# A change to a kernel

A Trainium2 kernel in Tile. Each change is traced through the code before it is run; then its result is given, and at the end why.

## The inputs

From the reference program:

~~~python
D_MODEL = 2048
BATCH = 1
SEQ = 256
DEPTH = 1
GLA_WIDTH = D_MODEL // 2
ATT_WIDTH = D_MODEL - GLA_WIDTH
MIX_WIDTH = GLA_WIDTH + ATT_WIDTH
GLA_HEADS = 4
GLA_DV = GLA_WIDTH // GLA_HEADS
GLA_DK = GLA_DV // 2
GLA_QK = GLA_HEADS * GLA_DK
GLA_GATE_RANK = 16
GLA_GATE_TAU = 16.0
GLA_CHUNK = 64
ATT_HD = 128
ATT_HEADS = ATT_WIDTH // ATT_HD
DIL_CONFIGS = ((128, 1), (512, 4), (2048, 16))
ATT_BLOCK = 128
ROPE_THETA = 10000.0
D_FF = 5632
FFN_RESIDUAL_WEIGHT = 0.5
EPS = 1e-6
IN_SIZES = (GLA_QK, GLA_QK, GLA_WIDTH, GLA_GATE_RANK, GLA_WIDTH, ATT_WIDTH, ATT_WIDTH, ATT_WIDTH)
D_IN = sum(IN_SIZES)
kernel_name = "hymba_gla_dilated_macaron_layer"
_drawn_inputs = setup_inputs
def setup_inputs(seed: int = 0) -> dict:
    key = jax.random.key(seed)
    ks = jax.random.split(key, 20)
    f32 = jnp.float32
    def w(k_, shape, fan_in):
        return jax.random.normal(k_, shape, f32) * (fan_in ** -0.5)
    def gain(k_, n):
        return 1.0 + 0.02 * jax.random.normal(k_, (DEPTH, n), f32)
    return {
        "x": jax.random.normal(ks[0], (BATCH, SEQ, D_MODEL), f32),
        "ffn1_norm": gain(ks[1], D_MODEL),
        "ffn1_w_gate": w(ks[2], (DEPTH, D_MODEL, D_FF), D_MODEL),
        "ffn1_w_up": w(ks[3], (DEPTH, D_MODEL, D_FF), D_MODEL),
        "ffn1_w_down": w(ks[4], (DEPTH, D_FF, D_MODEL), D_FF),
        "mix_norm": gain(ks[5], D_MODEL),
        "w_in": w(ks[6], (DEPTH, D_MODEL, D_IN), D_MODEL),
        "gla_gate_up": w(ks[7], (DEPTH, GLA_GATE_RANK, GLA_QK), GLA_GATE_RANK),
        "gla_gate_bias": 0.1 * jax.random.normal(ks[8], (DEPTH, GLA_QK), f32),
        "gla_out_norm": gain(ks[9], GLA_DV),
        "att_q_norm": gain(ks[10], ATT_HD),
        "att_k_norm": gain(ks[11], ATT_HD),
        "w_out": w(ks[12], (DEPTH, MIX_WIDTH, D_MODEL), MIX_WIDTH),
        "ffn2_norm": gain(ks[13], D_MODEL),
        "ffn2_w_gate": w(ks[14], (DEPTH, D_MODEL, D_FF), D_MODEL),
        "ffn2_w_up": w(ks[15], (DEPTH, D_MODEL, D_FF), D_MODEL),
        "ffn2_w_down": w(ks[16], (DEPTH, D_FF, D_MODEL), D_FF),
    }
def setup_inputs(seed=0):
    import zlib
    import numpy as np
    out = dict(_drawn_inputs(seed))
    spreads = {}
    factors = {'ffn1_norm': 5.268,
     'mix_norm': 3.346,
     'gla_gate_bias': 3.629,
     'gla_out_norm': 7.094,
     'att_q_norm': 8.0,
     'att_k_norm': 8.0,
     'ffn2_norm': 7.601}
    for name, (base, spread) in spreads.items():
        noise = np.random.default_rng([zlib.crc32(name.encode()), seed]).standard_normal(out[name].shape)
        drawn = base * np.exp(spread * noise) if base else spread * noise
        out[name] = __import__('jax').numpy.asarray(drawn.astype(out[name].dtype))
    for name, factor in factors.items():
        out[name] = (out[name] * factor).astype(out[name].dtype)
    return out
~~~

## The kernel

This version passes the check below.

~~~python
import concourse.bass as bass
import concourse.tile as tile
from concourse import mybir
F32 = mybir.dt.float32
F32R = mybir.dt.float32r
U32 = mybir.dt.uint32
AF = mybir.ActivationFunctionType
ALU = mybir.AluOpType
AX = mybir.AxisListType
P = 128
S = 256
D = 2048
FF = 5632
KT = D // P
FT = FF // P
NT = S // P
EPS = 1e-6
WBUF = 4
WARM = 7
GH, GDK, GDV, RANK = 4, 128, 256, 16
AH, HD = 8, 128
C_QG, C_KG, C_VG, C_GL, C_RG, C_QA, C_KA, C_VA = 0, 512, 1024, 2048, 2064, 3088, 4112, 5136
def layer_kernel(tc, x, ffn1_norm, ffn1_w_gate, ffn1_w_up, ffn1_w_down, mix_norm, w_in,
                 gla_gate_up, gla_gate_bias, gla_out_norm, att_q_norm, att_k_norm, w_out,
                 ffn2_norm, ffn2_w_gate, ffn2_w_up, ffn2_w_down, c_sq, c_rope, c_mask, out):
    nc = tc.nc
    x, out = x[0], out[0]
    PSUM = bass.MemoryType.PSUM
    from contextlib import ExitStack
    with ExitStack() as es:
        cst = es.enter_context(tc.tile_pool(name="cst", bufs=1))
        wp = es.enter_context(tc.tile_pool(name="wp", bufs=2))
        pacc = es.enter_context(tc.tile_pool(name="pacc", bufs=6, space=PSUM))
        ptp = es.enter_context(tc.tile_pool(name="ptp", bufs=2, space=PSUM))
        def acc_bank():
            return pacc.tile([P, 512], F32, name="acc", tag="acc")
        def t512(name):
            return cst.tile([P, 512], F32, name=name, tag="t512", bufs=4)
        def tp_bank():
            return ptp.tile([P, 512], F32, name="tp", tag="tp")
        xs = cst.tile([P, NT, D], F32, name="xs")
        hh = cst.tile([P, KT, S], F32R, name="hh")
        hl = cst.tile([P, KT, S], F32R, name="hl")
        ident = cst.tile([P, P], F32, name="ident")
        graw = cst.tile([KT, 3, P], F32, name="graw")
        gT = cst.tile([P, 3 * KT], F32, name="gT")
        mhalf = cst.tile([P, 8], F32, name="mhalf")
        ss = cst.tile([P, NT, 4], F32, name="ss")
        ssum = cst.tile([P, NT], F32, name="ssum")
        rt = cst.tile([P, NT], F32, name="rt")
        rq = cst.tile([P, NT], F32, name="rq")
        junk = cst.tile([P, 512], F32, name="junk")
        def load_x(c):
            for t in range(NT):
                eng = nc.scalar if t else nc.sync
                eng.dma_start(xs[:, t, c * 512:(c + 1) * 512], x[t * P:(t + 1) * P, c * 512:(c + 1) * 512])
        nc.vector.memset(mhalf, -0.5)
        warm = t512("warm")
        nc.vector.memset(warm, 0.0)
        wb = tp_bank()
        for _ in range(WARM):
            nc.tensor.matmul(wb[:, :P], lhsT=warm[:, :P], rhs=warm[:, :P], start=True, stop=True)
        nc.scalar.activation(junk[:, 0:8], mhalf, AF.Silu)
        load_x(0)
        nc.sync.dma_start(ident, c_sq[:, 0:P])
        def transpose(dst, src):
            n = src.shape[0]
            nc.tensor.transpose(dst, src, ident[:n, :n])
        def load_gain(i, g):
            rows = graw[:, i, :]
            nc.scalar.dma_start(rows, g[0].rearrange("(k p) -> k p", p=P))
            b = tp_bank()
            transpose(b[:, :KT], rows)
            nc.vector.tensor_copy(gT[:, i * KT:(i + 1) * KT], b[:, :KT])
        load_gain(0, ffn1_norm)
        def split(dst_h, dst_l, src):
            nc.scalar.activation(dst_h, src, AF.Copy)
            nc.vector.tensor_sub(dst_l, src, dst_h.bitcast(F32))
        def norm_block(t, c, gi):
            b = tp_bank()
            for j in range(4):
                transpose(b[:, j * P:(j + 1) * P], xs[:, t, (4 * c + j) * P:(4 * c + j + 1) * P])
            hf = t512("hf").rearrange("p (j q) -> p j q", j=4)
            g = gT[:, gi * KT + 4 * c:gi * KT + 4 * c + 4].unsqueeze(2).to_broadcast([P, 4, P])
            nc.vector.tensor_mul(hf, b.rearrange("p (j q) -> p j q", j=4), g)
            split(hh[:, 4 * c:4 * c + 4, t * P:(t + 1) * P], hl[:, 4 * c:4 * c + 4, t * P:(t + 1) * P], hf)
        def stat_block(t, c):
            nc.scalar.activation(junk, xs[:, t, c * 512:(c + 1) * 512], AF.Square, accum_out=ss[:, t, c:c + 1])
        def rsqrt(dst, src):
            nc.gpsimd.tensor_tensor(dst, src, mhalf[:, :src.shape[-1]], op=ALU.pow)
        def norm_finish(t):
            nc.vector.tensor_reduce(ssum[:, t:t + 1], ss[:, t, :], axis=AX.X, op=ALU.add)
            nc.vector.tensor_scalar(ssum[:, t:t + 1], ssum[:, t:t + 1], 1.0 / D, EPS, op0=ALU.mult, op1=ALU.add)
            rsqrt(rt[:, t:t + 1], ssum[:, t:t + 1])
        def pair_jobs(srcs, rows):
            return [(srcs, k, i % 2) for i, k in enumerate(rows)]
        def pair(w, c0):
            return [(w, c0), (w, c0 + 512)]
        KIN, KFF = range(KT), range(FT)
        KOUT = list(range(8, KT)) + list(range(8))
        jobs = []
        for wg, wu, wd in ((ffn1_w_gate[0], ffn1_w_up[0], ffn1_w_down[0]), (ffn2_w_gate[0], ffn2_w_up[0], ffn2_w_down[0])):
            for b in range(FF // 512):
                jobs += pair_jobs([(wg, b * 512), (wu, b * 512)], KIN)
            for c in (0, 1024):
                jobs += pair_jobs(pair(wd, c), KFF)
            if wg.tensor.name == ffn1_w_gate.tensor.name:
                for c in (C_QA, C_KA, C_VA):
                    jobs += pair_jobs(pair(w_in[0], c), KIN)
                jobs += ["low"]
                for c in (C_QG, C_VG, C_RG):
                    jobs += pair_jobs(pair(w_in[0], c), KIN)
                for c in (0, 1024):
                    jobs += pair_jobs(pair(w_out[0], c), KOUT)
        AHEAD = 2
        ready = []
        raws = [None]
        started = []
        def wtile(name):
            return wp.tile([P, 2, 512], F32R, name=name, tag=name, bufs=WBUF)
        def prepare():
            if not jobs:
                return
            job = jobs.pop(0)
            if job == "low":
                raw = wp.tile([P, KT, P], F32, name="raw", tag="raw", bufs=3)
                nc.sync.dma_start(raw, w_in[0, :, C_GL:C_GL + P].rearrange("(k p) f -> p k f", p=P))
                got = []
                for i in range(2):
                    wh, wl = (wtile(n).rearrange("p j f -> p (j f)").rearrange("p (k f) -> p k f", f=P) for n in ("wh", "wl"))
                    split(wh, wl, raw[:, 8 * i:8 * i + 8, :])
                    got.append((wh, wl))
                ready.extend(got)
                return
            srcs, k, i = job
            if i == 0:
                raw = raws[0] = wp.tile([P, 2, 2, 512], F32, name="raw", tag="raw", bufs=3)
                (w0, c0), (w1, c1) = srcs
                rows = slice(k * P, (k + 2) * P)
                if not started:
                    started.append(True)
                    for kk in range(2):
                        for j, (w, c) in enumerate(srcs):
                            nc.sync.dma_start(raw[:, kk, j, :], w[(k + kk) * P:(k + kk + 1) * P, c:c + 512])
                elif w0 is w1:
                    nc.sync.dma_start(raw.rearrange("p k j f -> p k (j f)"),
                                      w0[rows, c0:c0 + 1024].rearrange("(k p) f -> p k f", p=P))
                else:
                    for j, (w, c) in enumerate(srcs):
                        nc.sync.dma_start(raw[:, :, j, :], w[rows, c:c + 512].rearrange("(k p) f -> p k f", p=P))
            wh, wl = wtile("wh"), wtile("wl")
            split(wh, wl, raws[0][:, i])
            ready.append((wh, wl))
        def weights():
            while jobs and len(ready) <= AHEAD:
                prepare()
            return ready.pop(0)
        def products(ps, t, acts, ws, first, last, js=((0, 1),)):
            for jj in js:
                for i, ((ah, al, k), (wh, wl)) in enumerate(zip(acts, ws)):
                    sh = ah[:, k, t * P:(t + 1) * P]
                    sl = al[:, k, t * P:(t + 1) * P]
                    for j in jj:
                        nc.tensor.matmul(ps[j], lhsT=sh, rhs=wh[:, j, :], start=first and i == 0, stop=False)
                    for j in jj:
                        nc.tensor.matmul(ps[j], lhsT=sh, rhs=wl[:, j, :], start=False, stop=False)
                    for j in jj:
                        nc.tensor.matmul(ps[j], lhsT=sl, rhs=wh[:, j, :], start=False, stop=last and i == len(ws) - 1)
        later = []
        def run_later(n):
            for _ in range(min(n, len(later))):
                later.pop(0)()
        def column_pair(acts, evac, span=28, due=None, extra=None, final=False):
            ps = [None] * NT
            n = len(acts)
            total = done = 0
            i = 0
            while i < n:
                if i == due:
                    done += len(later)
                    run_later(len(later))
                if extra and i in extra:
                    extra[i]()
                g = WBUF if final and i == n - WBUF else 1
                ws = [weights() for _ in range(g)]
                for t in range(NT):
                    step = 2 * i + t
                    total = max(total, done + len(later))
                    go = max(-(-total * min(step + 1, span) // span) - done, 0)
                    done += min(go, len(later))
                    run_later(go)
                    if i == 0:
                        ps[t] = [acc_bank(), acc_bank()]
                    last = i + g == n
                    products(ps[t], t, acts[i:i + g], ws, i == 0, last, ((0,), (1,)) if g > 1 else ((0, 1),))
                    if last:
                        evac(t, ps[t])
                i += g
        hacts = [(hh, hl, k) for k in range(KT)]
        def ffn(name, done, extra=None, final=False):
            with tc.tile_pool(name=name, bufs=1, reuse_waits="tile") as fp:
                uh = fp.tile([P, FT, S], F32R, name="uh")
                ul = fp.tile([P, FT, S], F32R, name="ul")
                for b in range(FF // 512):
                    def evac(t, ps, b=b):
                        sg, u = t512("sg"), t512("u")
                        nc.scalar.activation(sg, ps[0], AF.Silu, scale=rt[:, t:t + 1])
                        nc.vector.scalar_tensor_tensor(u, ps[1], rt[:, t:t + 1], sg, op0=ALU.mult, op1=ALU.mult)
                        tb = tp_bank()
                        for j in range(4):
                            transpose(tb[:, j * P:(j + 1) * P], u[:, j * P:(j + 1) * P])
                        split(uh[:, 4 * b:4 * b + 4, t * P:(t + 1) * P], ul[:, 4 * b:4 * b + 4, t * P:(t + 1) * P],
                              tb.rearrange("p (j q) -> p j q", j=4))
                    if b:
                        column_pair(hacts, evac)
                    else:
                        column_pair(hacts, evac, span=16, due=14 if extra else 8, extra=extra)
                for cp in range(2):
                    def evac(t, ps, cp=cp):
                        for j in range(2):
                            c = 2 * cp + j
                            blk = xs[:, t, c * 512:(c + 1) * 512]
                            nc.vector.scalar_tensor_tensor(blk, ps[j], 0.5, blk, op0=ALU.mult, op1=ALU.add)
                            done(t, c, blk)
                    column_pair([(uh, ul, k) for k in range(FT)], evac, final=final and cp == 1)
        def first(c):
            if c < 3:
                load_x(c + 1)
            for t in range(NT):
                norm_block(t, c, 0)
                later.append(lambda t=t: stat_block(t, c))
                if c == 3:
                    later.append(lambda t=t: norm_finish(t))
            if c in (2, 3):
                load_gain(c - 1, (mix_norm, ffn2_norm)[c - 2])
        def renorm(t, c, gi):
            later.append(lambda: norm_block(t, c, gi))
            later.append(lambda: stat_block(t, c))
            if c == 3:
                later.append(lambda: norm_finish(t))
        ffn("ffn1", lambda t, c, blk: renorm(t, c, 1), {4 * c: (lambda c=c: first(c)) for c in range(4)})
        with tc.tile_pool(name="mix", bufs=1, reuse_waits="tile") as mp:
            oah = mp.tile([P, AH, S], F32R, name="oah")
            oal = mp.tile([P, AH, S], F32R, name="oal")
            tabs = mp.tile([P, 4, NT, P], F32, name="tabs", tag="tabs")
            bm = mp.tile([P, 3 * P], F32, name="bm")
            csq = mp.tile([P, 3, P], F32, name="csq")
            gup = mp.tile([RANK, 512], F32, name="gup")
            gon = mp.tile([P, GDV], F32, name="gon")
            dec = mp.tile([P, NT, 8], F32, name="dec")
            def big(name, dt=F32):
                return mp.tile([P, 2048], dt, name=name, tag="big", bufs=4)
            def small(name):
                return mp.tile([P, 8], F32, name=name, tag="small", bufs=8)
            gq = mp.tile([P, 2 * P], F32, name="gq", tag="sc", bufs=6)
            rope = mp.tile([P, 2 * P], F32, name="rope", tag="sc", bufs=6)
            rv = rope.rearrange("p (t f) -> p t f", t=NT)
            ld = nc.gpsimd.dma_start
            ld(rv, c_rope.rearrange("(t p) f -> p t f", p=P))
            ld(gq[:, 0:P], att_q_norm[0:1, :].to_broadcast([P, HD]))
            ld(gq[:, P:2 * P], att_k_norm[0:1, :].to_broadcast([P, HD]))
            ld(bm[:, 0:P], c_mask[0:P, 0:P])
            ld(bm[:, P:3 * P], c_mask[P:2 * P, :])
            ld(csq, c_sq[:, P:4 * P].rearrange("p (a q) -> p a q", a=3))
            ld(gup, gla_gate_up[0])
            ld(gon, gla_out_norm[0:1, :].to_broadcast([P, GDV]))
            def rotary_table(i, f):
                for hf in range(2):
                    h0, h1 = hf * 64, 64 - hf * 64
                    for tb, c0, g0, sg in ((0, 0, h0, f), (1, 64, h1, f if hf else -f)):
                        g = gq[:, i * P + g0:i * P + g0 + 64].unsqueeze(1).to_broadcast([P, NT, 64])
                        nc.vector.scalar_tensor_tensor(tabs[:, 2 * i + tb, :, h0:h0 + 64], rv[:, :, c0:c0 + 64], sg, g,
                                                       op0=ALU.mult, op1=ALU.mult)
            def query_scale():
                nc.vector.tensor_scalar(rq, rt, GDK ** -0.5, None, op0=ALU.mult)
            later.append(query_scale)
            later.append(lambda: rotary_table(0, HD ** -0.5))
            later.append(lambda: rotary_table(1, 1.0))
            def head_scale(src, n, w):
                sq, a, rs = small("sq"), small("a"), small("rs")
                for h in range(n):
                    nc.scalar.activation(junk[:, :w], src[:, h * w:(h + 1) * w], AF.Square, accum_out=sq[:, h:h + 1])
                nc.vector.tensor_scalar(a[:, :n], sq[:, :n], 1.0 / w, EPS, op0=ALU.mult, op1=ALU.add)
                rsqrt(rs[:, :n], a[:, :n])
                return rs
            def rotate(i, dst, t, half, xn):
                rs = head_scale(xn, 4, HD)
                m1, m2 = t512("m1"), t512("m2")
                v = lambda a: a.rearrange("p (h d) -> p h d", h=4)
                nc.vector.tensor_mul(v(xn), v(xn), rs[:, :4].unsqueeze(2).to_broadcast([P, 4, HD]))
                A = tabs[:, 2 * i, t, :].unsqueeze(1).to_broadcast([P, 4, HD])
                B = tabs[:, 2 * i + 1, t, :]
                nc.vector.tensor_mul(v(m1), v(xn), A)
                nc.vector.tensor_mul(v(m2)[:, :, 0:64], v(xn)[:, :, 64:128], B[:, 0:64].unsqueeze(1).to_broadcast([P, 4, 64]))
                nc.vector.tensor_mul(v(m2)[:, :, 64:128], v(xn)[:, :, 0:64], B[:, 64:128].unsqueeze(1).to_broadcast([P, 4, 64]))
                nc.vector.tensor_add(m1, m1, m2)
                tb = tp_bank()
                for h in range(4):
                    transpose(tb[:, h * P:(h + 1) * P], m1[:, h * P:(h + 1) * P])
                nc.scalar.activation(dst[:, 4 * half:4 * half + 4, t * P:(t + 1) * P], v(tb), AF.Copy)
            def store(dst, after=None):
                def f(t, ps):
                    for j in range(2):
                        blk = dst[:, t, j * 512:(j + 1) * 512]
                        nc.scalar.activation(blk, ps[j], AF.Copy, scale=rt[:, t:t + 1])
                        if after:
                            later.append(lambda blk=blk, j=j: after(t, j, blk))
                return f
            def tok(a):
                return a.rearrange("p (t f) -> p t f", t=NT)
            xq, qT = big("xq"), big("qT")
            qTv = qT.rearrange("p (h s) -> p h s", h=AH)
            column_pair(hacts, store(tok(xq), lambda t, j, b: rotate(0, qTv, t, j, b)), span=14, due=8)
            xk, kT = big("xk"), big("kT")
            kTv = kT.rearrange("p (h s) -> p h s", h=AH)
            column_pair(hacts, store(tok(xk), lambda t, j, b: rotate(1, kTv, t, j, b)))
            va = big("va")
            vav = tok(va)
            heads = {}
            def scores(h):
                b = tp_bank()
                for t in range(NT):
                    nc.tensor.matmul(b[:, t * P:t * P + (t + 1) * P], lhsT=qTv[:, h, t * P:(t + 1) * P],
                                     rhs=kTv[:, h, :(t + 1) * P], start=True, stop=True)
                sc = mp.tile([P, 3 * P], F32, name="sc", tag="sc", bufs=6)
                nc.vector.tensor_add(sc, b[:, :3 * P], bm)
                nm, l, li = small("nm"), small("l"), small("li")
                for t in range(NT):
                    cols = sc[:, t * P:t * P + (t + 1) * P]
                    nc.vector.reduce_max(nm[:, t:t + 1], cols, axis=AX.X, negate=True)
                    nc.scalar.activation(cols, cols, AF.Exp, bias=nm[:, t:t + 1], accum_out=l[:, t:t + 1])
                nc.vector.reciprocal(li[:, :2], l[:, :2])
                for t in range(NT):
                    cols = sc[:, t * P:t * P + (t + 1) * P]
                    nc.vector.tensor_scalar(cols, cols, li[:, t:t + 1], None, op0=ALU.mult)
                heads[h] = sc
            def values(h):
                sc = heads.pop(h)
                tb = tp_bank()
                for j in range(3):
                    transpose(tb[:, j * P:(j + 1) * P], sc[:, j * P:(j + 1) * P])
                pT = mp.tile([P, 3 * P], F32, name="pT", tag="sc", bufs=6)
                nc.scalar.activation(pT, tb[:, :3 * P], AF.Copy)
                ob = tp_bank()
                v0, v1 = (vav[:, t, h * HD:(h + 1) * HD] for t in range(NT))
                nc.tensor.matmul(ob[:, 0:P], lhsT=v0, rhs=pT[:, 0:P], start=True, stop=True)
                nc.tensor.matmul(ob[:, P:S], lhsT=v0, rhs=pT[:, P:2 * P], start=True, stop=False)
                nc.tensor.matmul(ob[:, P:S], lhsT=v1, rhs=pT[:, 2 * P:3 * P], start=False, stop=True)
                split(oah[:, h, :], oal[:, h, :], ob[:, 0:S])
            column_pair(hacts, store(vav))
            def both(f, h):
                f(h)
                f(h + 1)
            for h in range(0, AH, 2):
                later.append(lambda h=h: both(scores, h))
                if h:
                    later.append(lambda h=h: both(values, h - 2))
            later.append(lambda: both(values, AH - 2))
            def t4k(name):
                return mp.tile([P, NT, 512], F32, name=name, tag=name, bufs=1)
            qg, kg, la, e1, e2, e3 = (t4k(n) for n in ("qg", "kg", "la", "e1", "e2", "e3"))
            def gate_low():
                gb = acc_bank()
                for k in range(KT):
                    if k % 8 == 0:
                        wh, wl = weights()
                    h, l = wh[:, k % 8, :], wl[:, k % 8, :]
                    nc.tensor.matmul(gb[:, :S], lhsT=h, rhs=hh[:, k, :], start=k == 0, stop=False)
                    nc.tensor.matmul(gb[:, :S], lhsT=h, rhs=hl[:, k, :], start=False, stop=False)
                    nc.tensor.matmul(gb[:, :S], lhsT=l, rhs=hh[:, k, :], start=False, stop=k == KT - 1)
                gbias = t512("gbias")
                ld(gbias, gla_gate_bias[0:1, :].to_broadcast([P, 512]))
                gl = mp.tile([RANK, 3 * P], F32, name="gl", tag="sc", bufs=6)
                nc.vector.tensor_copy(gl[:, :S], gb[:RANK, :S])
                for t in range(NT):
                    b = tp_bank()
                    nc.tensor.matmul(b, lhsT=gl[:, t * P:(t + 1) * P], rhs=gup, start=True, stop=True)
                    lg, ab = t512("lg"), t512("ab")
                    nc.vector.scalar_tensor_tensor(lg, b, rt[:, t:t + 1], gbias, op0=ALU.mult, op1=ALU.add)
                    nc.vector.scalar_tensor_tensor(ab, lg, -1.0, lg, op0=ALU.mult, op1=ALU.min)
                    nc.scalar.activation(ab, ab, AF.Exp)
                    nc.scalar.activation(ab, ab, AF.Ln, bias=1.0)
                    nc.vector.scalar_tensor_tensor(la[:, t, :], lg, 0.0, ab, op0=ALU.min, op1=ALU.subtract)
            gate_low()
            def decays(t):
                b = tp_bank()
                for h in range(GH):
                    nc.tensor.matmul(b[:, h * P:(h + 1) * P], lhsT=la[:, t, h * P:(h + 1) * P], rhs=csq[:, 0, :],
                                     start=True, stop=True)
                bt, db = t512("bt"), t512("db")
                nc.scalar.activation(bt, b, AF.Copy)
                v = lambda a: a.rearrange("p (c i) -> p c i", i=64)
                nc.vector.tensor_sub(v(db), v(bt), v(bt)[:, :, 31:32].to_broadcast([P, 8, 64]))
                nc.scalar.activation(e1[:, t, :], db, AF.Exp)
                nc.scalar.activation(e2[:, t, :], db, AF.Exp, scale=-1.0)
                nc.scalar.activation(e3[:, t, :], bt, AF.Exp)
                nc.vector.tensor_copy(dec[:, t, :], v(e3[:, t, :])[:, :, 63])
            def scaled(t):
                for src, dsts in ((qg, (e1, e3)), (kg, (e2,))):
                    tb = tp_bank()
                    for h in range(GH):
                        transpose(tb[:, h * P:(h + 1) * P], src[:, t, h * P:(h + 1) * P])
                    for d in dsts:
                        nc.vector.tensor_mul(d[:, t, :], tb, d[:, t, :])
                b = tp_bank()
                nc.tensor.matmul(b, lhsT=csq[:, 1, :], rhs=la[:, t, :], start=True, stop=True)
                er = t512("er")
                nc.scalar.activation(er, b, AF.Exp)
                nc.vector.tensor_mul(kg[:, t, :], kg[:, t, :], er)
            def evac_qk(t, ps):
                nc.scalar.activation(qg[:, t, :], ps[0], AF.Copy, scale=rq[:, t:t + 1])
                nc.scalar.activation(kg[:, t, :], ps[1], AF.Copy, scale=rt[:, t:t + 1])
            column_pair(hacts, evac_qk, span=32)
            vg, on = big("vg"), big("on")
            vgv, onv = tok(vg), tok(on)
            sms = {}
            def intra(t):
                b = tp_bank()
                for h in range(GH):
                    nc.tensor.matmul(b[:, h * P:(h + 1) * P], lhsT=e2[:, t, h * P:(h + 1) * P],
                                     rhs=e1[:, t, h * P:(h + 1) * P], start=True, stop=True)
                if t == 0:
                    sms["both"] = mp.tile([P, NT, 512], F32, name="sm", tag="tabs")
                sm = sms["both"][:, t, :]
                nc.gpsimd.memset(sm, 0.0)
                v = lambda a: a.rearrange("p (h i) -> p h i", h=GH)
                nc.vector.copy_predicated(v(sm), csq[:, 2, :].bitcast(U32).unsqueeze(1).to_broadcast([P, GH, P]), v(b))
                sms[t] = sm
            for f in (decays, scaled, intra):
                for t in range(NT):
                    later.append(lambda f=f, t=t: f(t))
            column_pair(hacts, store(vgv))
            def gla_head(h):
                st = [None]
                bs = [tp_bank(), tp_bank()]
                for c in range(3):
                    rows = slice((c % 2) * 64, (c % 2) * 64 + 64)
                    kv = bs[c // 2][:, (c % 2) * GDV:(c % 2) * GDV + GDV]
                    nc.tensor.matmul(kv, lhsT=kg[rows, c // 2, h * P:(h + 1) * P],
                                     rhs=vgv[rows, c // 2, h * GDV:(h + 1) * GDV], start=True, stop=True)
                    sn = mp.tile([P, 3 * P], F32, name="st", tag="sc", bufs=6)[:, :GDV]
                    if c == 0:
                        nc.vector.tensor_copy(sn, kv)
                    else:
                        nc.vector.scalar_tensor_tensor(sn, st[c], dec[:, c // 2, 2 * h + c % 2:2 * h + c % 2 + 1],
                                                       kv, op0=ALU.mult, op1=ALU.add)
                    st.append(sn)
                b = tp_bank()
                for t in range(NT):
                    for c in (2 * t, 2 * t + 1):
                        q0 = (c % 2) * 64
                        cols = slice(h * P + q0, h * P + q0 + 64)
                        oc = b[q0:q0 + 64, t * GDV:(t + 1) * GDV]
                        nc.tensor.matmul(oc, lhsT=sms[t][:, cols], rhs=vgv[:, t, h * GDV:(h + 1) * GDV],
                                         start=True, stop=c == 0)
                        if c:
                            nc.tensor.matmul(oc, lhsT=e3[:, t, cols], rhs=st[c], start=False, stop=True)
                rs = head_scale(b, NT, GDV)
                nc.vector.tensor_mul(onv[:, :, h * GDV:(h + 1) * GDV], b.rearrange("p (t d) -> p t d", t=NT),
                                     rs[:, :NT].unsqueeze(2).to_broadcast([P, NT, GDV]))
            ogh, ogl = big("ogh", F32R), big("ogl", F32R)
            oghv, oglv = (a.rearrange("p (k s) -> p k s", k=AH) for a in (ogh, ogl))
            def gated(t, j, sg):
                v = lambda a: a.rearrange("p (h d) -> p h d", h=2)
                nc.vector.tensor_mul(v(sg), v(sg), gon.unsqueeze(1).to_broadcast([P, 2, GDV]))
                nc.vector.tensor_mul(sg, sg, onv[:, t, j * 512:(j + 1) * 512])
                tb = tp_bank()
                for i in range(4):
                    transpose(tb[:, i * P:(i + 1) * P], sg[:, i * P:(i + 1) * P])
                split(oghv[:, 4 * j:4 * j + 4, t * P:(t + 1) * P], oglv[:, 4 * j:4 * j + 4, t * P:(t + 1) * P],
                      tb.rearrange("p (j q) -> p j q", j=4))
            def evac_r(t, ps):
                for j in range(2):
                    sg = t512("sg")
                    nc.scalar.activation(sg, ps[j], AF.Silu, scale=rt[:, t:t + 1])
                    later.append(lambda j=j, sg=sg: gated(t, j, sg))
            for h in range(GH):
                later.append(lambda h=h: gla_head(h))
            column_pair(hacts, evac_r)
            oacts = [(oah, oal, k) for k in range(8)] + [(oghv, oglv, k) for k in range(8)]
            for cp in range(2):
                def evac(t, ps, cp=cp):
                    for j in range(2):
                        c = 2 * cp + j
                        blk = xs[:, t, c * 512:(c + 1) * 512]
                        nc.vector.tensor_add(blk, blk, ps[j])
                        renorm(t, c, 2)
                column_pair(oacts, evac, span=4, due=8 if cp == 0 else None)
        def done2(t, c, blk):
            eng = nc.scalar if c % 2 else nc.sync
            eng.dma_start(out[t * P:(t + 1) * P, c * 512:(c + 1) * 512], blk)
        ffn("ffn2", done2, final=True)
_INS = ['x', 'ffn1_norm', 'ffn1_w_gate', 'ffn1_w_up', 'ffn1_w_down', 'mix_norm', 'w_in', 'gla_gate_up',
        'gla_gate_bias', 'gla_out_norm', 'att_q_norm', 'att_k_norm', 'w_out', 'ffn2_norm', 'ffn2_w_gate',
        'ffn2_w_up', 'ffn2_w_down']
def _constants():
    import numpy as np
    i = np.arange(P)
    same = (i[:, None] // 64) == (i[None, :] // 64)
    tri = same & (i[:, None] <= i[None, :])
    rev = same & (i[:, None] > i[None, :])
    sq = np.concatenate([np.eye(P), tri / 16.0, rev / 16.0, tri], axis=1).astype(np.float32)
    inv = (1.0 / (np.float32(10000.0) ** (np.arange(64, dtype=np.float32) / np.float32(64)))).astype(np.float32)
    ang = np.arange(S, dtype=np.float32)[:, None] * inv[None, :]
    rope = np.concatenate([np.cos(ang), np.sin(ang)], axis=1).astype(np.float32)
    d = np.arange(S)[:, None] - np.arange(S)[None, :]
    cnt = ((d >= 0) & (d <= 128)).astype(int) + ((d >= 0) & (d % 4 == 0)) + ((d >= 0) & (d % 16 == 0))
    mask = np.where(cnt > 0, np.log(np.maximum(cnt, 1)), -1e30).astype(np.float32)
    return {"c_sq": sq, "c_rope": rope, "c_mask": mask}
def kernel(**inputs):
    import numpy as _np
    import concourse.bacc as _bacc
    import concourse.tile as _tile
    from concourse import mybir as _mybir
    from concourse.bass_utils import run_bass_kernel_spmd as _run
    nc = _bacc.Bacc("TRN2", target_bir_lowering=False, num_devices=1)
    arrays, args = {}, []
    for name, a in [(n, inputs[n]) for n in _INS] + list(_constants().items()):
        a = _np.ascontiguousarray(a)
        arrays[f"in_{name}_dram"] = a
        args.append(nc.dram_tensor(f"in_{name}_dram", a.shape, _mybir.dt.from_np(a.dtype), kind="ExternalInput").ap())
    args.append(nc.dram_tensor("out_0_dram", (1, S, D), _mybir.dt.float32, kind="ExternalOutput").ap())
    with _tile.TileContext(nc, schedule_with_timeline_sim=True) as tc:
        layer_kernel(tc, *args)
    r = _run(nc, [arrays], core_ids=[0])
    return r.results[0]["out_0_dram"]
~~~

## The check

Each version is built for the chip and then run in the instruction-level simulator with its race detector on. The run must end, and the outputs must be finite and agree with the reference within bounds. A version can fail by a data race, a semaphore race, a deadlock, NaN or inf, wrong values, a read of memory that it has not written, or a refusal by the build. The simulator fills memory that was never written with NaN and refuses most reads of bytes that still belong to an earlier tile. Tile gives a tile its slot at its first write; tiles of one tag take their slots in the order in which the code first writes them, while other ready work may be reordered; a deadlock over slots is found when the kernel is built.

## Change 1, to the kernel above

~~~diff
--- before.py
+++ after.py
@@ -20,11 +20,10 @@
 GH, GDK, GDV, RANK = 4, 128, 256, 16
 AH, HD = 8, 128
 C_QG, C_KG, C_VG, C_GL, C_RG, C_QA, C_KA, C_VA = 0, 512, 1024, 2048, 2064, 3088, 4112, 5136
-def layer_kernel(tc, x, ffn1_norm, ffn1_w_gate, ffn1_w_up, ffn1_w_down, mix_norm, w_in,
-                 gla_gate_up, gla_gate_bias, gla_out_norm, att_q_norm, att_k_norm, w_out,
-                 ffn2_norm, ffn2_w_gate, ffn2_w_up, ffn2_w_down, c_sq, c_rope, c_mask, out):
+def layer_kernel(tc, x, xT, gains, gla_gate_up, gla_gate_bias, gla_out_norm, att_q_norm, att_k_norm,
+                 w_ff1, w_dn1, w_mix, w_low, w_out, w_ff2, w_dn2, c_sq, c_rope, c_mask, out):
     nc = tc.nc
-    x, out = x[0], out[0]
+    out = out[0]
     PSUM = bass.MemoryType.PSUM
     from contextlib import ExitStack
     with ExitStack() as es:
@@ -42,7 +41,6 @@
         hh = cst.tile([P, KT, S], F32R, name="hh")
         hl = cst.tile([P, KT, S], F32R, name="hl")
         ident = cst.tile([P, P], F32, name="ident")
-        graw = cst.tile([KT, 3, P], F32, name="graw")
         gT = cst.tile([P, 3 * KT], F32, name="gT")
         mhalf = cst.tile([P, 8], F32, name="mhalf")
         ss = cst.tile([P, NT, 4], F32, name="ss")
@@ -50,10 +48,6 @@
         rt = cst.tile([P, NT], F32, name="rt")
         rq = cst.tile([P, NT], F32, name="rq")
         junk = cst.tile([P, 512], F32, name="junk")
-        def load_x(c):
-            for t in range(NT):
-                eng = nc.scalar if t else nc.sync
-                eng.dma_start(xs[:, t, c * 512:(c + 1) * 512], x[t * P:(t + 1) * P, c * 512:(c + 1) * 512])
         nc.vector.memset(mhalf, -0.5)
         warm = t512("warm")
         nc.vector.memset(warm, 0.0)
@@ -61,18 +55,11 @@
         for _ in range(WARM):
             nc.tensor.matmul(wb[:, :P], lhsT=warm[:, :P], rhs=warm[:, :P], start=True, stop=True)
         nc.scalar.activation(junk[:, 0:8], mhalf, AF.Silu)
-        load_x(0)
-        nc.sync.dma_start(ident, c_sq[:, 0:P])
+        nc.scalar.dma_start(gT, gains)
+        nc.gpsimd.dma_start(ident, c_sq[:, 0:P])
         def transpose(dst, src):
             n = src.shape[0]
             nc.tensor.transpose(dst, src, ident[:n, :n])
-        def load_gain(i, g):
-            rows = graw[:, i, :]
-            nc.scalar.dma_start(rows, g[0].rearrange("(k p) -> k p", p=P))
-            b = tp_bank()
-            transpose(b[:, :KT], rows)
-            nc.vector.tensor_copy(gT[:, i * KT:(i + 1) * KT], b[:, :KT])
-        load_gain(0, ffn1_norm)
         def split(dst_h, dst_l, src):
             nc.scalar.activation(dst_h, src, AF.Copy)
             nc.vector.tensor_sub(dst_l, src, dst_h.bitcast(F32))
@@ -92,26 +79,10 @@
             nc.vector.tensor_reduce(ssum[:, t:t + 1], ss[:, t, :], axis=AX.X, op=ALU.add)
             nc.vector.tensor_scalar(ssum[:, t:t + 1], ssum[:, t:t + 1], 1.0 / D, EPS, op0=ALU.mult, op1=ALU.add)
             rsqrt(rt[:, t:t + 1], ssum[:, t:t + 1])
-        def pair_jobs(srcs, rows):
-            return [(srcs, k, i % 2) for i, k in enumerate(rows)]
-        def pair(w, c0):
-            return [(w, c0), (w, c0 + 512)]
-        KIN, KFF = range(KT), range(FT)
-        KOUT = list(range(8, KT)) + list(range(8))
-        jobs = []
-        for wg, wu, wd in ((ffn1_w_gate[0], ffn1_w_up[0], ffn1_w_down[0]), (ffn2_w_gate[0], ffn2_w_up[0], ffn2_w_down[0])):
-            for b in range(FF // 512):
-                jobs += pair_jobs([(wg, b * 512), (wu, b * 512)], KIN)
-            for c in (0, 1024):
-                jobs += pair_jobs(pair(wd, c), KFF)
-            if wg.tensor.name == ffn1_w_gate.tensor.name:
-                for c in (C_QA, C_KA, C_VA):
-                    jobs += pair_jobs(pair(w_in[0], c), KIN)
-                jobs += ["low"]
-                for c in (C_QG, C_VG, C_RG):
-                    jobs += pair_jobs(pair(w_in[0], c), KIN)
-                for c in (0, 1024):
-                    jobs += pair_jobs(pair(w_out[0], c), KOUT)
+        jobs = [(w, i, k) for w in (w_ff1, w_dn1) for i in range(w.shape[0]) for k in range(2)]
+        jobs += [(w_mix, i, k) for i in range(3 * KT // 2) for k in range(2)] + ["low"]
+        jobs += [(w_mix, i, k) for i in range(3 * KT // 2, 3 * KT) for k in range(2)]
+        jobs += [(w, i, k) for w in (w_out, w_ff2, w_dn2) for i in range(w.shape[0]) for k in range(2)]
         AHEAD = 2
         ready = []
         raws = [None]
@@ -124,7 +95,7 @@
             job = jobs.pop(0)
             if job == "low":
                 raw = wp.tile([P, KT, P], F32, name="raw", tag="raw", bufs=3)
-                nc.sync.dma_start(raw, w_in[0, :, C_GL:C_GL + P].rearrange("(k p) f -> p k f", p=P))
+                nc.sync.dma_start(raw, w_low.rearrange("p (k f) -> p k f", f=P))
                 got = []
                 for i in range(2):
                     wh, wl = (wtile(n).rearrange("p j f -> p (j f)").rearrange("p (k f) -> p k f", f=P) for n in ("wh", "wl"))
@@ -132,24 +103,16 @@
                     got.append((wh, wl))
                 ready.extend(got)
                 return
-            srcs, k, i = job
-            if i == 0:
+            w, i, k = job
+            if k == 0:
                 raw = raws[0] = wp.tile([P, 2, 2, 512], F32, name="raw", tag="raw", bufs=3)
-                (w0, c0), (w1, c1) = srcs
-                rows = slice(k * P, (k + 2) * P)
-                if not started:
-                    started.append(True)
-                    for kk in range(2):
-                        for j, (w, c) in enumerate(srcs):
-                            nc.sync.dma_start(raw[:, kk, j, :], w[(k + kk) * P:(k + kk + 1) * P, c:c + 512])
-                elif w0 is w1:
-                    nc.sync.dma_start(raw.rearrange("p k j f -> p k (j f)"),
-                                      w0[rows, c0:c0 + 1024].rearrange("(k p) f -> p k f", p=P))
-                else:
-                    for j, (w, c) in enumerate(srcs):
-                        nc.sync.dma_start(raw[:, :, j, :], w[rows, c:c + 512].rearrange("(k p) f -> p k f", p=P))
+                flat = raw.rearrange("p k j f -> p (k j f)")
+                parts = 1 if started else 4
+                started.append(True)
+                for c in range(0, 2048, 2048 // parts):
+                    nc.sync.dma_start(flat[:, c:c + 2048 // parts], w[i, :, c:c + 2048 // parts])
             wh, wl = wtile("wh"), wtile("wl")
-            split(wh, wl, raws[0][:, i])
+            split(wh, wl, raws[0][:, k])
             ready.append((wh, wl))
         def weights():
             while jobs and len(ready) <= AHEAD:
@@ -214,7 +177,7 @@
                     if b:
                         column_pair(hacts, evac)
                     else:
-                        column_pair(hacts, evac, span=16, due=14 if extra else 8, extra=extra)
+                        column_pair(hacts, evac, span=16, due=15 if extra else 8, extra=extra)
                 for cp in range(2):
                     def evac(t, ps, cp=cp):
                         for j in range(2):
@@ -223,22 +186,31 @@
                             nc.vector.scalar_tensor_tensor(blk, ps[j], 0.5, blk, op0=ALU.mult, op1=ALU.add)
                             done(t, c, blk)
                     column_pair([(uh, ul, k) for k in range(FT)], evac, final=final and cp == 1)
-        def first(c):
-            if c < 3:
-                load_x(c + 1)
-            for t in range(NT):
-                norm_block(t, c, 0)
-                later.append(lambda t=t: stat_block(t, c))
-                if c == 3:
-                    later.append(lambda t=t: norm_finish(t))
-            if c in (2, 3):
-                load_gain(c - 1, (mix_norm, ffn2_norm)[c - 2])
+        xTv = xT.rearrange("(k p) s -> p k s", p=P)
+        def first(i):
+            xt = t512("xt").rearrange("p (k s) -> p k s", k=2)
+            nc.scalar.dma_start(xt, xTv[:, 2 * i:2 * i + 2, :])
+            for j in range(2):
+                k = 2 * i + j
+                g = gT[:, k:k + 1]
+                nc.scalar.activation(hh[:, k, :], xt[:, j, :], AF.Copy, scale=g)
+                nc.vector.scalar_tensor_tensor(hl[:, k, :], xt[:, j, :], g, hh[:, k, :].bitcast(F32),
+                                               op0=ALU.mult, op1=ALU.subtract)
+        def load_x(t):
+            tc.keep_in_program_order(nc.sync.dma_start(xs[:, t, :], x[t * P:(t + 1) * P, :]))
+            for c in range(4):
+                later.append(lambda c=c: stat_block(t, c))
+            later.append(lambda: norm_finish(t))
         def renorm(t, c, gi):
             later.append(lambda: norm_block(t, c, gi))
             later.append(lambda: stat_block(t, c))
             if c == 3:
                 later.append(lambda: norm_finish(t))
-        ffn("ffn1", lambda t, c, blk: renorm(t, c, 1), {4 * c: (lambda c=c: first(c)) for c in range(4)})
+        ahead = {2 * i: (lambda i=i: first(i + 2)) for i in range(KT // 2 - 2)}
+        ahead.update({9 + 2 * t: (lambda t=t: load_x(t)) for t in range(NT)})
+        first(0)
+        first(1)
+        ffn("ffn1", lambda t, c, blk: renorm(t, c, 1), ahead)
         with tc.tile_pool(name="mix", bufs=1, reuse_waits="tile") as mp:
             oah = mp.tile([P, AH, S], F32R, name="oah")
             oal = mp.tile([P, AH, S], F32R, name="oal")
@@ -257,13 +229,13 @@
             rv = rope.rearrange("p (t f) -> p t f", t=NT)
             ld = nc.gpsimd.dma_start
             ld(rv, c_rope.rearrange("(t p) f -> p t f", p=P))
-            ld(gq[:, 0:P], att_q_norm[0:1, :].to_broadcast([P, HD]))
-            ld(gq[:, P:2 * P], att_k_norm[0:1, :].to_broadcast([P, HD]))
+            ld(gq[:, 0:P], att_q_norm.unsqueeze(0).to_broadcast([P, HD]))
+            ld(gq[:, P:2 * P], att_k_norm.unsqueeze(0).to_broadcast([P, HD]))
             ld(bm[:, 0:P], c_mask[0:P, 0:P])
             ld(bm[:, P:3 * P], c_mask[P:2 * P, :])
             ld(csq, c_sq[:, P:4 * P].rearrange("p (a q) -> p a q", a=3))
-            ld(gup, gla_gate_up[0])
-            ld(gon, gla_out_norm[0:1, :].to_broadcast([P, GDV]))
+            ld(gup, gla_gate_up)
+            ld(gon, gla_out_norm.unsqueeze(0).to_broadcast([P, GDV]))
             def rotary_table(i, f):
                 for hf in range(2):
                     h0, h1 = hf * 64, 64 - hf * 64
@@ -369,7 +341,7 @@
                     nc.tensor.matmul(gb[:, :S], lhsT=h, rhs=hl[:, k, :], start=False, stop=False)
                     nc.tensor.matmul(gb[:, :S], lhsT=l, rhs=hh[:, k, :], start=False, stop=k == KT - 1)
                 gbias = t512("gbias")
-                ld(gbias, gla_gate_bias[0:1, :].to_broadcast([P, 512]))
+                ld(gbias, gla_gate_bias.unsqueeze(0).to_broadcast([P, 512]))
                 gl = mp.tile([RANK, 3 * P], F32, name="gl", tag="sc", bufs=6)
                 nc.vector.tensor_copy(gl[:, :S], gb[:RANK, :S])
                 for t in range(NT):
@@ -490,9 +462,34 @@
             eng = nc.scalar if c % 2 else nc.sync
             eng.dma_start(out[t * P:(t + 1) * P, c * 512:(c + 1) * 512], blk)
         ffn("ffn2", done2, final=True)
-_INS = ['x', 'ffn1_norm', 'ffn1_w_gate', 'ffn1_w_up', 'ffn1_w_down', 'mix_norm', 'w_in', 'gla_gate_up',
-        'gla_gate_bias', 'gla_out_norm', 'att_q_norm', 'att_k_norm', 'w_out', 'ffn2_norm', 'ffn2_w_gate',
-        'ffn2_w_up', 'ffn2_w_down']
+def _pairs(*ws):
+    import numpy as np
+    a = np.stack(ws)
+    n, k, f = a.shape
+    nb = f * n // 1024
+    if n == 1:
+        a = a[0].reshape(k // 256, 2, P, nb, 2, 512).transpose(3, 0, 2, 1, 4, 5)
+    else:
+        a = a.reshape(2, k // 256, 2, P, nb, 512).transpose(4, 1, 3, 2, 0, 5)
+    return a.reshape(nb * (k // 256), P, 2048)
+def _layout(i):
+    import numpy as np
+    i = {n: np.asarray(a) for n, a in i.items()}
+    x, w_in, w_out = i["x"][0], i["w_in"][0], i["w_out"][0]
+    cols = (C_QA, C_KA, C_VA, C_QG, C_VG, C_RG)
+    return {
+        "x": x,
+        "xT": x.T,
+        "gains": np.concatenate([i[n][0].reshape(KT, P).T for n in ("ffn1_norm", "mix_norm", "ffn2_norm")], axis=1),
+        **{n: i[n][0] for n in ("gla_gate_up", "gla_gate_bias", "gla_out_norm", "att_q_norm", "att_k_norm")},
+        "w_ff1": _pairs(i["ffn1_w_gate"][0], i["ffn1_w_up"][0]),
+        "w_dn1": _pairs(i["ffn1_w_down"][0]),
+        "w_mix": np.concatenate([_pairs(w_in[:, c:c + 1024]) for c in cols]),
+        "w_low": w_in[:, C_GL:C_GL + P].reshape(KT, P, P).transpose(1, 0, 2).reshape(P, KT * P),
+        "w_out": _pairs(np.concatenate([w_out[1024:], w_out[:1024]])),
+        "w_ff2": _pairs(i["ffn2_w_gate"][0], i["ffn2_w_up"][0]),
+        "w_dn2": _pairs(i["ffn2_w_down"][0]),
+    }
 def _constants():
     import numpy as np
     i = np.arange(P)
@@ -515,7 +512,7 @@
     from concourse.bass_utils import run_bass_kernel_spmd as _run
     nc = _bacc.Bacc("TRN2", target_bir_lowering=False, num_devices=1)
     arrays, args = {}, []
-    for name, a in [(n, inputs[n]) for n in _INS] + list(_constants().items()):
+    for name, a in {**_layout(inputs), **_constants()}.items():
         a = _np.ascontiguousarray(a)
         arrays[f"in_{name}_dram"] = a
         args.append(nc.dram_tensor(f"in_{name}_dram", a.shape, _mybir.dt.from_np(a.dtype), kind="ExternalInput").ap())
~~~

### Trace

1. Hunks in order.
- Signature: separate weights become `w_ff1, w_dn1, w_mix, w_low, w_out, w_ff2, w_dn2`, plus `xT` and `gains`; `x` loses its batch index.
- `graw`, the old `load_x` and `load_gain` go; `gT` is filled by one DMA on the scalar queue, and `ident` by one on gpsimd.
- `jobs` becomes triples (tensor, block, half).
- `prepare`: one contiguous DMA per `raw` (tag "raw", 3 slots), four for the first.
- `due` 14 becomes 15.
- `first(i)` builds `hh`/`hl` from `xt` (tag "t512", 4 slots); `load_x(t)` fills `xs` and queues statistics.
- Broadcast sources lose a leading axis.
- `_pairs` and `_layout` build host arrays; `kernel` iterates over them.

2. Do positional arguments match? `_layout` yields x, xT, gains, then gla_gate_up, gla_gate_bias, gla_out_norm, att_q_norm, att_k_norm, then w_ff1, w_dn1, w_mix, w_low, w_out, w_ff2, w_dn2; `_constants` yields c_sq, c_rope, c_mask, then out. The signature has that order exactly. `out = out[0]` remains, and `x` is [256, 2048] because `_layout` takes `i["x"][0]`.

3. `gains`: each gain reshaped (16,128) and transposed gives [128,16]; three side by side give [128,48], the shape of `gT`. Column k at partition p is gain[k*128+p]. `first` reads `gT[:, k:k+1]`; `norm_block` reads from `gi * KT + 4 * c` with gi 1 or 2, which is mix_norm or ffn2_norm. The order agrees.

4. `_pairs` with two weights: shape (2,2048,5632), nb = 5632*2//1024 = 11. It is reshaped to (2,8,2,128,11,512); the axes are j, kpair, k, p, b, f. Transpose (4,1,3,2,0,5) gives b, kpair, p, k, j, f, hence 88 blocks of [128,2048]. `raw.rearrange("p k j f -> p (k j f)")` takes that very order. `ps[0]` is gate (j=0) and `ps[1]` is up, as the evacuation wants.

5. One weight: w_down (5632,2048) has nb=2 and reshapes to (22,2,128,2,2,512). Transposed (3,0,2,1,4,5) it is column block, kpair, p, k, j, f: 44 blocks, 88 halves for two passes of FT=44. Each 1024-column slice of `w_in` gives 8 blocks, six make 48. `range(3 * KT // 2)` covers 24 blocks, which is QA, KA, VA; "low" follows; 24 to 47 are QG (q and k together), VG, RG. The `column_pair` order is q, k, v, `gate_low`, qk, vg, r. `w_out` is concatenated [1024:] first, matching `oacts`, whose first eight are the attention heads. 16 blocks, 32 halves, two passes of 16. All consistent.

6. `w_low`: (2048,128) becomes (16,128,128), transposed to p, k, f and flattened; the DMA splits "p (k f)" into [128,16,128], the shape of that `raw`. Each half `raw[:, 8 * i:8 * i + 8, :]` still holds k = 8i..8i+7, which `gate_low` indexes by `k % 8`.

7. First `raw`: `started` is empty, so parts is 4 and c is 0, 512, 1024, 1536, covering all 2048 columns. Afterward parts is 1. Only k == 0 allocates, and k == 1 splits `raws[0][:, 1]`. No column goes unwritten.

8. Is every `hh` column written before its matmul in code order? `first(0)`, `first(1)` cover k 0..3. Keys 0,2,..,10 call `first(2)`..`first(7)`. At i=0 k=4,5 are written; at i=4 k=8,9; at i=10 k=14,15. Each leads its use by four iterations. The lines `hh[:, k, :]` and `hl[:, k, :]` write all 256 tokens, so both t halves are filled.

9. Slot question: t512 has four slots. `warm` takes one, `xt0`, `xt1`, `xt2` three; `xt3` (at i=2) needs `warm`'s slot, whose readers are the early matmuls. `xt4` needs `xt0`'s, read by the activations and subtractions emitted before the loop. The DMA for `xt4` sits on the scalar queue behind the activations it waits for, and VectorE's subtraction depends on those same earlier activations and on nothing later. At i=15 `sg` and `u` take slots whose `xt` readers are long emitted. No cycle appears.

10. Legality: the scalar activation has a [P,1] scale from `gT`, which the Trainium skill's ScalarE page allows as a pointer operand, with SBUF input and output. `scalar_tensor_tensor` has two SBUF tensors, both from partition 0, so the quadrant hang rule has no bite. `hh` and `hl` are written as F32R. Copy computes x*g, rounded to the output; the subtraction takes (x*g) - hh. The same split as before, without the transpose; values agree to rounding.

11. Is `rt` ready at the evacuation? `load_x(0)` at i=9 appends four statistics and a finish; at t=0 step is 18, min(19,16)=16, total=5, so go=5. `load_x(1)` at i=11 has total 10, done 5, go 5. At `due` 15 nothing remains. Thus `norm_finish(0)` and `norm_finish(1)` precede both evacuations at i=15. In the lambdas c is bound by default, and t belongs to its `load_x` call.

12. `xs` is read first by `stat_block`, then by the down-projection residual; both follow `load_x`, which writes `xs[:, t, :]` whole. `norm_block(t, c, 0)` no longer exists, so nothing transposes `xs` before it lands. `ident` is first used in the first evacuation, after its DMA. Tile's dependencies order these.

13. `tc.keep_in_program_order(...)`: its definition is not printed and the Trainium skill does not say what it does. If it pins the SP queue, the `xs` load waits behind `raw` loads for earlier jobs, whose slots are freed by splits and matmuls that use `hh` columns already emitted. Later `raw` loads wait on an `xs` load that has no slot wait. Pinning makes no cycle.

14. Broadcasts: `att_q_norm` is now (128,), `unsqueeze(0)` gives [1,128], broadcast to [128,128]; `gla_gate_bias` (512,) and `gla_out_norm` (256,) likewise; `gla_gate_up` is already (16,512), equal to `gup`. Removed names (`graw`, `load_gain`, `pair`, `KIN`) have no surviving reader.

15. Weighing: no layout, order or slot fault was found. The riskiest new access is the `hh`/`hl` write by `first`, closed by the keys `2 * i` calling `first(i + 2)`; the residual doubt is the unseen builder call. The forecast is a pass.

Verdict before the run: it passes the check (chance of passing: 88 in 100).

### Result

The version passed the check.

## Why change 1 passed

A near version read memory that it had not written, or went out of bounds:

~~~text
RuntimeError: Attempt to read data for sbuf tensor hh_68 (id: 7) accessed memory that's uninitialized
~~~

From that version to this one:

~~~diff
--- before.py
+++ after.py
@@ -208,5 +208,5 @@
                 later.append(lambda: norm_finish(t))
         ahead = {2 * i: (lambda i=i: first(i + 2)) for i in range(KT // 2 - 2)}
-        ahead.update({9 + t: (lambda t=t: load_x(t)) for t in range(NT)})
+        ahead.update({9 + 2 * t: (lambda t=t: load_x(t)) for t in range(NT)})
         first(0)
         first(1)
~~~

The place most easily broken is the one dictionary `ahead`, which holds two kinds of work. Its first line gives keys 0, 2, 4, 6, 8, 10, calling `first(2)` to `first(7)`. The line `ahead.update({9 + 2 * t: (lambda t=t: load_x(t)) for t in range(NT)})` adds 9 and 11. These are odd, so no key is replaced. `first(0)` and `first(1)` cover k 0 to 3, and `first(7)` at i=10 writes k 14 and 15, before `products` reads them at i=14 and 15.

The near version used `9 + t`, keys 9 and 10. Python's `update` replaces the entry at 10, so `first(7)` is lost and `load_x(1)` takes its place. Columns 14 and 15 of `hh` and `hl` are then not written before `products` reads them at i=14 and 15. The message reports an uninitialized read of `hh_68`. It names no reading instruction; the reader is likely the matmul whose `lhsT` is `ah[:, k, t * P:(t + 1) * P]` with k = 14 and t = 0.

The deciding rule is Python's: a dictionary keeps one value per key, so the key sets must be disjoint. The checker's part, refusing unwritten bytes, shows in the message. No skill page bears on it.

On a chip. No chip run of this version is shown, and a pass in the simulator leaves that open.

The trace in hindsight. Step 8 decided it: "Keys 0,2,..,10 call `first(2)`..`first(7)`", with k 14 and 15 written at i=10. Step 11 places `load_x` at i=9 and i=11. Together they show disjoint keys, but no step asks whether `update` could replace an entry, which is the risk the near version met; the closing is implied rather than tested. Step 13 rested on an unprinted definition, `tc.keep_in_program_order`; the pass settles that the build accepts the call and that no deadlock follows, not what the call does. The pass also bears out the conclusion of step 9, that the slots make no deadlock, and, in the simulator, the host layouts of steps 4 to 6.

To carry over. When a change schedules several kinds of work through one dictionary keyed by loop index, write out every key set and check that `update` replaces none, then check that each column of the buffer still has a writer before its first read.
